# A change to a kernel

A Trainium2 kernel in raw Bass. Each change is traced through the code before it is run; then its result is given, and at the end why.

## The inputs

From the reference program:

~~~python
D_MODEL = 1024
BATCH = 1
SEQ = 512
DEPTH = 1
HEAD_DIM = 64
RWKV_HEADS = 4
RWKV_N = 64
RWKV_W = RWKV_HEADS * RWKV_N
RWKV_DECAY_RANK = 64
RWKV_AAA_RANK = 64
RWKV_GATE_RANK = 128
RWKV_LN_EPS = 64e-5
MLSTM_HEADS = 4
MLSTM_DV = 64
MLSTM_DK = 32
MLSTM_W = MLSTM_HEADS * MLSTM_DV
MLSTM_CONV = 4
MLSTM_CHUNK = 64
GATE_SOFTCAP = 15.0
SWA_Q_HEADS = 4
SWA_KV_HEADS = 2
SWA_WINDOW = 128
SWA_W = SWA_Q_HEADS * HEAD_DIM
SWA_KV_W = SWA_KV_HEADS * HEAD_DIM
FOX_HEADS = 4
FOX_W = FOX_HEADS * HEAD_DIM
ATTN_BLOCK = 128
REL_BUCKETS = 32
REL_MAX_DIST = 128
D_FF = 2816
FFN_CONV = 3
NORM_EPS = 1e-6
RWKV_SPLITS = (RWKV_W, RWKV_W, RWKV_W, RWKV_DECAY_RANK, RWKV_AAA_RANK, RWKV_GATE_RANK)
MLSTM_SPLITS = (2 * MLSTM_HEADS * MLSTM_DK, MLSTM_W, MLSTM_W, MLSTM_HEADS, MLSTM_HEADS)
SWA_SPLITS = (SWA_W, SWA_KV_W, SWA_KV_W)
FOX_SPLITS = (FOX_W, FOX_W, FOX_W, FOX_HEADS)
GROUP_SPLITS = (sum(RWKV_SPLITS), sum(MLSTM_SPLITS), sum(SWA_SPLITS), sum(FOX_SPLITS))
CHUNK = 64
def setup_inputs(seed=0):
    out = dict(first_inputs(seed))
    for name, value in second_inputs(seed + 1).items():
        if name != "x":
            out[name + "_2"] = value
    return out
def setup_inputs(seed=0):
    import zlib
    import numpy as np
    out = dict(_drawn_inputs(seed))
    spreads = {}
    factors = {'rwkv_w_up': 3.314,
     'rwkv_ln_b': 5.078,
     'mlstm_conv_b': 2.866,
     'mlstm_b_i': 8.0,
     'swa_sinks': 8.0,
     'ffn_conv_b': 4.006,
     'ffn1_norm_2': 8.0,
     'mix_norm_2': 3.45,
     'b_a_2': 61.751,
     'gla_out_norm_2': 64.0,
     'ffn2_norm_2': 31.92,
     'final_norm_2': 7.455}
    for name, (base, spread) in spreads.items():
        noise = np.random.default_rng([zlib.crc32(name.encode()), seed]).standard_normal(out[name].shape)
        drawn = base * np.exp(spread * noise) if base else spread * noise
        out[name] = jnp.asarray(drawn.astype(out[name].dtype))
    for name, factor in factors.items():
        out[name] = (out[name] * factor).astype(out[name].dtype)
    return out
~~~

## The kernel

This version passes the check below. Parts that the changes do not touch are left out, as marked.

~~~python
import math
from contextlib import ExitStack
import numpy as np
import concourse.bass as bass
from concourse import mybir
F = mybir.dt.float32
R = mybir.dt.float32r
ALU = mybir.AluOpType
ACT = mybir.ActivationFunctionType
AX = mybir.AxisListType
MUL, ADD, SUB, MAX, MIN = ALU.mult, ALU.add, ALU.subtract, ALU.max, ALU.min
T = 512
NEG = -1.0e30
class Queue:
    def __init__(self, nc, ctx, name):
        self.name = name
        self.sem = ctx.enter_context(nc.semaphore("s_" + name))
        self.items, self.n, self.passed = [], 0, {}
    def wait(self, *points):
        for d in points:
            if isinstance(d, list):
                self.wait(*d)
            elif d is not None and self.passed.get(id(d[0]), 0) < d[1]:
                self.passed[id(d[0])] = d[1]
                self.items.append((None, d[0], d[1]))
    def do(self, fn, *points):
        self.n += 1
        self.put(fn, self.sem, 1, *points)
        return (self.sem, self.n)
    def put(self, fn, sem, by, *points):
        self.wait(*points)
        self.items.append((fn, sem, by))
    def quiet(self, fn, *points):
        self.put(fn, None, 0, *points)
    def dma(self, fn, counter, *points):
        counter.n += 16
        self.put(fn, counter.sem, 16, *points)
        return (counter.sem, counter.n)
    def run(self, eng):
        for fn, sem, by in self.items:
            if fn is None:
                eng.wait_ge(sem, by)
            elif sem is None:
                fn(eng)
            else:
                fn(eng).then_inc(sem, by)
class Counter:
    def __init__(self, nc, ctx, name):
        self.sem, self.n = ctx.enter_context(nc.semaphore("d_" + name)), 0
class Bank:
    def __init__(self, nc, ctx, name):
        self.t = ctx.enter_context(nc.psum_tensor(name, [128, 512], F))
        self.free = None
class Banks:
    def __init__(self, banks):
        self.banks, self.i = banks, 0
    def next(self):
        b = self.banks[self.i % len(self.banks)]
        self.i += 1
        return b
class Prog:
    def __init__(self, nc, ctx):
        self.nc, self.ctx = nc, ctx
        self.pe = Queue(nc, ctx, "pe")
        self.av = Queue(nc, ctx, "act")
        self.dv = Queue(nc, ctx, "dve")
        self.po = Queue(nc, ctx, "pool")
        self.count = 0
    def sb(self, ctx, shape, dt=F):
        self.count += 1
        return ctx.enter_context(self.nc.sbuf_tensor(f"t{self.count}", list(shape), dt))
    def counter(self):
        self.count += 1
        return Counter(self.nc, self.ctx, f"c{self.count}")
    def act(self, out, in_, func, *deps, bias=0.0, scale=1.0, accum=None):
        return self.av.do(lambda e: e.activation(out, in_, func, bias=bias, scale=scale,
                                                 **({} if accum is None else {"accum_out": accum})), *deps)
    def copy(self, out, in_, *deps, q=None):
        if q is None or q is self.av:
            return self.av.do(lambda e: e.activation(out, in_, ACT.Copy), *deps)
        return q.do(lambda e: e.tensor_copy(out, in_), *deps)
    def tt(self, out, a, b, op, *deps, q=None):
        return (q or self.dv).do(lambda e: e.tensor_tensor(out, a, b, op), *deps)
    def ts(self, out, a, s1, s2, op0, op1, *deps, q=None):
        if s2 is None:
            return (q or self.dv).do(lambda e: e.tensor_scalar(out, a, s1, None, op0), *deps)
        return (q or self.dv).do(lambda e: e.tensor_scalar(out, a, s1, s2, op0, op1), *deps)
    def stt(self, out, a, s, b, op0, op1, *deps):
        return self.dv.do(lambda e: e.scalar_tensor_tensor(out=out, in0=a, scalar=s, in1=b, op0=op0, op1=op1), *deps)
    def reduce(self, out, in_, op, *deps):
        return self.dv.do(lambda e: e.tensor_reduce(out, in_, AX.X, op), *deps)
    def recip(self, out, in_, *deps):
        return self.dv.do(lambda e: e.reciprocal(out, in_), *deps)
    def scan(self, out, d0, d1, init, op0, op1, *deps):
        return self.dv.do(lambda e: e.tensor_tensor_scan(out, d0, d1, init, op0, op1), *deps)
    def mset(self, out, v, *deps, q=None):
        return (q or self.po).do(lambda e: e.memset(out, v), *deps)
    def mm(self, out, w, x, start, stop, *deps, last=False):
        fn = lambda e: e.matmul(out, w, x, start=start, stop=stop, skip_group_check=True)
        return self.pe.do(fn, *deps) if last else self.pe.quiet(fn, *deps)
    def tr(self, out, in_, ident, *deps, last=False):
        fn = lambda e: e.transpose(out, in_, ident)
        return self.pe.do(fn, *deps) if last else self.pe.quiet(fn, *deps)
RAW, CUT = 3, 5
class Stream:
    def __init__(self, p, ctx, units):
        sem = lambda n: ctx.enter_context(p.nc.semaphore(n))
        self.p, self.units = p, units
        self.raw = [p.sb(ctx, [128, 1024]) for _ in range(RAW)]
        self.hi = [p.sb(ctx, [128, 512], R) for _ in range(CUT)]
        self.lo = [p.sb(ctx, [128, 512], R) for _ in range(CUT)]
        self.s_load = [sem(f"s_load{n}") for n in range(RAW)]
        self.s_head, self.s_tail, self.s_used = sem("s_head"), sem("s_tail"), sem("s_used")
        self.pieces = [(u, h, min(h + 4, nk) - h) for u, (_, nk) in enumerate(units) for h in range(0, nk, 4)]
        self.cut = self.at = 0
    def loads(self, sp):
        cut = np.cumsum([(nk + 3) // 4 for _, nk in self.units])
        for u, (src, nk) in enumerate(self.units):
            if u >= RAW:
                sp.wait_ge(self.s_tail, int(cut[u - RAW]))
            sp.dma_start(self.raw[u % RAW][:, 0:nk * 128], src).then_inc(self.s_load[u % RAW], 16)
        for n in range(min(RAW, len(self.units))):
            sp.wait_ge(self.s_load[n], 16 * len(range(n, len(self.units), RAW)))
    def split(self, i):
        u, h, nk = self.pieces[i]
        raw = self.raw[u % RAW][:, h * 128:(h + nk) * 128]
        hi, lo = self.hi[i % CUT][:, 0:nk * 128], self.lo[i % CUT][:, 0:nk * 128]
        self.p.av.put(lambda e: e.activation(hi, raw, ACT.Copy), self.s_head, 1,
                         (self.s_load[u % RAW], 16 * (u // RAW + 1)), (self.s_used, i - CUT + 1))
        self.p.dv.put(lambda e: e.tensor_tensor(lo, raw, hi.bitcast(F), SUB), self.s_tail, 1,
                         (self.s_head, i + 1))
    def product(self, *args):
        g = self.parts(*args)
        while True:
            try:
                next(g)
            except StopIteration as end:
                return end.value
    def parts(self, out, units, xh, xl, *free):
# ... lines 140 to 142 left out
        while k < total:
# ... lines 144 to 146 left out
            i = self.at
            pe.wait((self.s_tail, i + 1), *free)
            nk = self.pieces[i][2]
            for j in range(nk):
                hi = self.hi[i % CUT][:, j * 128:j * 128 + 128]
                lo = self.lo[i % CUT][:, j * 128:j * 128 + 128]
                self.p.mm(out, hi, xh[k], k == 0, False, xl[k][1])
                self.p.mm(out, hi, xl[k][0], False, False)
                if j < nk - 1:
# ... lines 156 to 165 left out
def together(*gens):
    gens = list(gens)
    while gens:
        for g in list(gens):
            try:
                next(g)
            except StopIteration:
                gens.remove(g)
        yield
def drive(gens):
    gens = list(gens)
    while gens:
        for g in list(gens):
            try:
                next(g)
            except StopIteration:
                gens.remove(g)
VEC = ["norm_mix_pre", "norm_mix_post", "norm_ffn_pre", "norm_ffn_post", "rwkv_mu", "rwkv_w0", "rwkv_a0",
# ... lines 184 to 186 left out
WID = {"norm_mix_pre": 8, "norm_mix_post": 8, "norm_ffn_pre": 8, "norm_ffn_post": 8, "rwkv_mu": 8,
# ... lines 188 to 195 left out
NVEC = _at
CST = {"ident": 128, "ones": 128, "bones": 128,
# ... lines 198 to 204 left out
NCST = _at
CA = CPOS["m64"]
CB = CPOS["flip"]
# ... lines 208 to 211 left out
    def put(name, a, off=0):
        c[0:a.shape[0], CPOS[name] + off:CPOS[name] + off + a.shape[1]] = a
# ... lines 214 to 238 left out
def mixer1(p, A, bank, W, pk, cA, col, hH, hL, rB, state, rstd_of, tap):
    ident, ones, bones = (cA[:, CPOS[n]:CPOS[n] + 128] for n in ("ident", "ones", "bones"))
    HALF = [slice(0, 64), slice(64, 128)]
    def four(ap, w=128):
        return ap.rearrange("p (q t) -> p q t", q=4)
    def over(mask, n=4):
        return mask.unsqueeze(1).broadcast_to([128, n, 128])
    def run(xh, xl, fence, scratch, sq, acc):
        ctx = ExitStack()
        tile = lambda w=T: p.sb(ctx, [128, w])
        for q in (p.av, p.dv, p.po):
            q.wait(fence)
        cb = tile(CPOS["onehot"] - CB)
        ups = tile(512)
# ... lines 253 to 257 left out
        for q in (p.pe, p.av, p.dv, p.po):
            q.wait(cbt)
        C = {n: cb[:, CPOS[n] - CB:CPOS[n] - CB + CST[n]] for n in ("flip", "upS", "upI", "loM", "upM0", "neg",
                                                                      "reset128")}
# ... lines 262 to 268 left out
        part = p.ts(par[:, 12:14], pk[:, POS["rwkv_k_a"]:POS["rwkv_k_a"] + 2], -1.0, 1.0, MUL, ADD)
        p.av.wait(part)
        p.dv.wait(part)
        pb = Banks([bank[0], bank[1]])
        end, tok, used = {}, {}, {}
# ... lines 274 to 280 left out
        VX = tile(4 * 4 * 65)
        PP = tile(1280)
        O = [tile(256) for _ in range(2)]
        TR, UT, hb = tile(), tile(144), tile(1024)
        sm = tile(64)
        Y = {}
        ysf = [tile() for _ in range(4)]
        hl = [None] * 8
        slot = [0]
        def proj():
            def product():
                b = pb.next()
                m = yield from W.parts(b.t[:, :], 1, xh, xl, b.free)
                end["pe"] = m
                return b, m
            def plain(dst, *deps):
                b, m = yield from product()
                b.free = end["rB"] = t = p.tt(dst, b.t[:, :], rB[:, :], MUL, m, state["rB"], *deps)
                return t
            def halves(tiles, *deps):
                b, m = yield from product()
                for a in range(2):
                    t = p.stt(tiles[a][HALF[a], :], b.t[HALF[a], :], 0.125, rB[HALF[a], :], MUL, MUL, m,
                              state["rB"], *deps)
                b.free = end["rB"] = t
                return t
            def padded():
                b, m = yield from product()
                s = slot[0] = 1 - slot[0]
                b.free = end["rB"] = t = p.tt(zp[s][:, 3:], b.t[:, :], rB[:, :], MUL, m, state["rB"], zpf[s])
                return s, t
            def shifted(dst, i):
                s, t = yield from padded()
                a = p.act(dst[:, :], zp[s][:, 3:], ACT.Copy, t, scale=par[:, i:i + 1])
                zpf[s] = t = p.stt(dst[:, :], zp[s][:, 2:T + 2], col("rwkv_mu", i), dst[:, :], MUL, ADD, a)
                return t
# ... lines 317 to 377 left out
        P, PT = [sq[0], sq[1]], [acc, PP]
        pfree, tfree = list(state["sq"]), [state.get("acc_read"), None]
        ofree, count = [None, None], [0]
        def block(i, h, terms, width, vs, vt, v, dst, sink, *deps):
            b = ab.next()
            n = count[0] % 2
# ... lines 384 to 415 left out
        def turn(i, Yp, *deps):
            for c in range(2):
                m = p.tr(tb.t[:, 128 * c:128 * c + 128], O[i % 2][:, 128 * c:128 * c + 128], ident, tb.free,
                         *deps, last=c == 1)
            ofree[i % 2] = m
            for c in range(2):
                t = p.copy(Yp[c][:, 128 * i:128 * i + 128], tb.t[:, 128 * c:128 * c + 128], m)
            tb.free = t
            return t
        def tokens(src, dst, ready, *deps):
            for n in range(4):
                m = p.tr(tb.t[:, 128 * n:128 * n + 128], src[:, 128 * n:128 * n + 128], ident, ready, tb.free,
                         last=n == 3)
            t = dst(m)
            tb.free = t
            return t
        def attention():
# ... lines 433 to 467 left out
            H = hb
# ... lines 469 to 473 left out
            SV = VX[:, 0:T]
            vt = tokens(sv, lambda m: p.copy(SV, tb.t[:, :], m), tok["sv"])
            def swa_block(i, h):
                s0, width = (0, 128) if i == 0 else (128 * (i - 1), 256)
                kv = h // 2
                q = sqz[h % 2][kv][:, 128 * i:128 * i + 128]
                terms = [(q, sk[:, s0:s0 + width], 0, width),
                         (C["flip"], H[:, 256 * h + 256 - width:256 * h + 256], 0, width)]
                return block(i, h, terms, width, range(s0 // 128, i + 1), vt,
                             lambda n: SV[:, 128 * n + 64 * kv:128 * n + 64 * kv + 64],
                             O[i % 2], col("sinks", h), tok["sq", h % 2], tok["sk"], tH)
# ... lines 485 to 492 left out
            FV = VX[:, 0:1024].rearrange("p (n c) -> p n c", n=4)
# ... lines 494 to 496 left out
            def fox_block(i, h):
                j, a = h // 2, h % 2
                width = 128 * (i + 1)
                terms = [(fqz[j][a][:, 128 * i:128 * i + 128], fk[j][:, 0:width], 0, width),
                         (ident[:, 64 + h:65 + h].broadcast_to([128, 128]), TR[:, 0:width], 0, width),
                         (ident, C["neg"], width - 128, width)]
                return block(i, h, terms, width, range(i + 1), vt, lambda n: FV[:, n, 64 * h:64 * h + 64],
                             O[i % 2], None, tok["fq", j], tok["fk", j], tok["TR"])
# ... lines 505 to 512 left out
            VV = VX[:, :].rearrange("p (n h c) -> p n h c", n=4, h=4)
# ... lines 514 to 519 left out
            OM = hb[:, :].rearrange("p (n c) -> p n c", n=4)
            at = [0, 512, 896, 1152]
            GB, EE = sq[0], [sq[1], acc]
            ef, pf, gf = [foxed, foxed], [foxed] * 4, foxed
            nf = None
            for h in range(4):
# ... lines 526 to 530 left out
                for k in range(4):
                    w = T - 128 * k
                    E = EE[k % 2]
# ... lines 534 to 590 left out
        KK, RZ = [tile() for _ in range(2)], [tile() for _ in range(2)]
        Vt, Kt, Bt = tile(), tile(), tile()
        NT, QB, QK = tile(), tile(), tile()
        RS, SA, SS = tile(128), tile(128), tile(128)
        al = tile(4)
        def rwkv():
# ... lines 597 to 604 left out
            for j in range(2):
# ... lines 606 to 674 left out
                for g2 in range(2):
                    def masked(lhs, rhs, dst, mask):
                        b = rb.next()
                        for c in range(4):
                            n = slice(256 * g2 + 128 * (c // 2), 256 * g2 + 128 * (c // 2) + 128)
                            m = p.mm(b.t[:, 128 * c:128 * c + 128], lhs(c % 2)[:, n], rhs(c % 2)[:, n], True, True,
                                     b.free, *toks, last=c == 3)
                        b.free = t = p.tt(four(dst[:, :]), four(b.t[:, :]), over(mask), MUL, m, seq, prepped)
                        return t
# ... lines 684 to 725 left out
                    for nn in range(2):
# ... lines 727 to 739 left out
                        for a in range(2):
                            m = p.mm(b.t[:, 64 * a:64 * a + 64], TT[:, q[a]], RS[:, 64 * a:64 * a + 64], True, True,
                                     b.free, t, tTT, last=a == 1)
                        b.free = ts_ = p.copy(SA[:, :], b.t[:, 0:128], m, seq)
                        yield
                        if n < 3:
                            b = rb.next()
                            o = b.t[:, 0:128]
                            p.mm(o, Kt[:, ns], Vt[:, ns], True, False, b.free)
                            if n:
                                p.mm(o, ident, SS[:, :], False, False)
                            m = p.mm(o, Bt[:, ns], SA[:, :], False, True, ts_, last=True)
                            snew = (b, m)
                        by = rb.next()
                        for a in range(2):
                            o = by.t[HALF[a], 0:128]
                            hs = slice(64 * a, 64 * a + 64)
                            if n:
                                p.mm(o, SS[:, hs], RZ[a][:, ns], True, False, by.free)
                            p.mm(o, Vt[:, 128 * n + 64 * a:128 * n + 64 * a + 64], QK[:, q[a]], n == 0, False,
                                 by.free, tQ)
                            m = p.mm(o, SA[:, hs], QB[:, q[a]], False, True, tB, ts_, last=a == 1)
                        if n < 3:
                            b, ms_ = snew
                            b.free = sdone = p.ts(SS[:, :], b.t[:, 0:128], al[:, n:n + 1], None, MUL, None, ms_, m,
                                                  tal)
                        by.free = ty = p.copy(r[:, ns], by.t[:, 0:128], m, tr_)
                        seq = m
                        yield
                y, c1, c2 = r, tmp[6], tmp[0]
                b = rb.next()
                m = p.mm(b.t[:, :], bones, y[:, :], True, True, ty, b.free, last=True)
                b.free = t = p.stt(y[:, :], b.t[:, :], -1.0 / 64, y[:, :], MUL, ADD, m)
                s = p.act(c1[:, :], y[:, :], ACT.Square, t)
                yield
                b = rb.next()
                m = p.mm(b.t[:, :], bones, c1[:, :], True, True, s, b.free, last=True)
                b.free, x = rstd_of(b.t[:, :], 1.0 / 64, 64e-5, c1[:, :], m, s)
                x = p.tt(y[:, :], y[:, :], c1[:, :], MUL, x)
                x = p.ts(y[:, :], y[:, :], col("rwkv_ln_w", j), col("rwkv_ln_b", j), MUL, ADD, x)
                x = p.tt(y[:, :], y[:, :], v[:, :], ADD, x, tv2, q=p.po)
                yield
                b = rb.next()
                m = p.mm(b.t[:, :], ups[:, 256 + 128 * j:384 + 128 * j], gd[:, :], True, True, g, b.free, last=True)
                b.free = Y[j] = p.tt(y[:, :], b.t[:, :], y[:, :], MUL, m, x)
                old = [(q.sem, q.n) for q in (p.pe, p.dv, p.av, p.po)]
                while "proj" not in used:
                    yield
                hl[j] = split_tile(p, hH, hL, j, y[:, :], Y[j], used["proj"])
        drive([proj(), rwkv(), attention()])
        p.tap_y("y1", [rkv[0][0], rkv[1][0], mo[0], mo[1]] + ysf, [Y[k] for k in range(8)])
        ctx.close()
        return hl
    return run
def split_tile(p, hH, hL, k, src, *deps):
    a = p.copy(hH[k][:, :], src, *deps)
    return p.tt(hL[k][:, :], src, hH[k][:, :].bitcast(F), SUB, a)
def mixer2(p, A, bank, W, pk, cA, col, hH, hL, rB, state, rstd_of, tap):
    ident, ones = (cA[:, CPOS[n]:CPOS[n] + 128] for n in ("ident", "ones"))
    def run(xh, xl):
        ctx = ExitStack()
        tile = lambda w=T: p.sb(ctx, [128, w])
        m64 = tile(64)
        reset = tile(T)
        wa = tile(256)
        ld = p.counter()
        p.av.dma(lambda e: e.dma_start(m64[:, :], A["cst"][:, CPOS["m64"]:CPOS["m64"] + 64]), ld, state.get("x_pe"))
        p.av.dma(lambda e: e.dma_start(reset[:, :], A["cst"][:, CPOS["reset64"]:CPOS["reset64"] + T]), ld)
        small = p.av.dma(lambda e: e.dma_start(wa[0:16, :], A["w_a2_2"]), ld)
        z = [tile() for _ in range(13)]
        zt = [None] * 13
        Y = z[9:13] + [tile() for _ in range(4)]
# ... lines 812 to 817 left out
        def proj():
            def one(dst, *deps):
                b = pb.next()
                m = yield from W.parts(b.t[:, :], 1, xh, xl, b.free)
                b.free = t = p.tt(dst, b.t[:, :], rB[:, :], MUL, m, state["rB"], *deps)
                end["pe"], end["rB"] = m, t
                return t
# ... lines 825 to 845 left out
        hl = [None] * 8
        q, k, v, g = z[1:3], z[3:5], z[5:9], z[9:13]
        gb = Banks([bank[i] for i in (2, 3, 4, 5, 6)])
        B = [tile() for _ in range(2)]
        D = [tile() for _ in range(2)]
        E = [tile() for _ in range(2)]
        QX, QH = ([[tile() for _ in range(2)] for _ in range(2)] for _ in range(2))
        KH = k
        KX = [tile(2048) for _ in range(2)]
        PT = [tile(1024) for _ in range(2)]
        KT = [[tile() for _ in range(2)] for _ in range(2)]
        VT = [tile(), v[0], v[1], v[2]]
        S = KX
        dec = tile(16)
        def gla():
# ... lines 861 to 893 left out
                def decay(n, a0, a1, clamp):
                    d = p.tt(D4 if n == 0 else D[j][:, 0:8 * n].rearrange("p (c t) -> p c t", c=8), a0, a1, SUB,
                             Bt[j], dfree[j])
                    w = T if n == 0 else 8 * n
                    if clamp:
                        d = p.ts(D[j][:, 0:w], D[j][:, 0:w], 1280.0, None, MIN, None, d, q=p.po)
                    e = p.act(E[j][:, 0:w], D[j][:, 0:w], ACT.Exp, d, efree[j], scale=1.0 / 16)
                    dfree[j] = e
                    return e
# ... lines 903 to 959 left out
            for j in range(2):
                for c0 in (0, 4):
# ... lines 962 to 970 left out
                    for c in range(c0, min(c0 + 4, 7)):
                        inc = b.t[:, 128 * (c - c0):128 * (c - c0) + 128]
                        new = S[j][:, 128 * (c + 1):128 * (c + 1) + 128]
                        if c == 0:
                            st[j][1] = p.copy(new, inc, m, q=p.dv)
                        else:
                            st[j][c + 1] = p.stt(new, S[j][:, 128 * c:128 * c + 128],
                                                 dec[:, 8 * j + c:8 * j + c + 1], inc, MUL, ADD, m, st[j][c], dc[j])
                        b.free = st[j][c + 1]
                    yield
            ob = []
            for h in range(4):
                j, hh = h // 2, h % 2
                b = gb.next()
                for c in range(8):
                    o = b.t[:, 64 * c:64 * c + 64]
                    if c:
                        p.mm(o, S[j][:, 128 * c:128 * c + 128], QH[j][hh][:, 64 * c:64 * c + 64], True, False,
                             st[j][c], qh[j], b.free)
                    at = hh * 512 + 64 * c
                    m = p.mm(o, VT[h][:, 128 * (c // 2):128 * (c // 2) + 128], PT[j][:, at:at + 64], c == 0, True,
                             ptt[j], vtt[h], b.free, last=c == 7)
                qs = E[h % 2]
                a = p.act(qs[:, :], b.t[:, :], ACT.Square, m, efree[h % 2])
                b2 = gb.next() if h != 3 else bank[7]
                m2 = p.mm(b2.t[:, :], ones, qs[:, :], True, True, a, b2.free, last=True)
                efree[h % 2] = m2
                rs = D[h % 2]
                b2.free, t = rstd_of(b2.t[:, :], 1.0 / 128, 1e-6, rs[:, :], m2, dfree[h % 2])
                b.free = t = p.stt(B[h % 2][:, :], b.t[:, :], col("gla_out_norm_2"), rs[:, :], MUL, MUL, t,
                                   ob[h - 2] if h >= 2 else None)
                dfree[h % 2] = t
                ob.append(t)
                while zt[9 + h] is None:
                    yield
                sg = p.act(g[h][:, :], g[h][:, :], ACT.Silu, zt[9 + h])
                Yt[h] = p.tt(g[h][:, :], B[h % 2][:, :], g[h][:, :], MUL, t, sg, q=p.po)
                ob[h] = Yt[h]
                yield
        drive([proj(), gla()])
        for h in range(4):
            hl[h] = split_tile(p, hH, hL, h, Y[h][:, :], end["pe"], Yt[h])
        p.tap_y("y2", Y, Yt)
        ctx.close()
        return hl
    return run
def build(nc, A, out, stages=(1, 2, 3, 4, 5, 6), taps=None):
    with ExitStack() as ctx:
        p = Prog(nc, ctx)
        bank = [Bank(nc, ctx, f"bank{i}") for i in range(8)]
        def units_of(w, ks):
            n, _, k, _ = w.shape
            res = []
            for c in range(n):
                for k0 in range(0, k, ks):
                    k1 = min(k0 + ks, k)
                    res.append((w[c, :, k0:k1, :].rearrange("p k c -> p (k c)"), k1 - k0))
            return res
        def pairs(a, b):
            return [x for ab in zip(a, b) for x in ab]
# ... lines 1031 to 1036 left out
                 5: pairs(units_of(A["ffn2_w_gate_2"], 8), units_of(A["ffn2_w_up_2"], 8))
                 + units_of(A["ffn2_w_down_2"], 8), 6: []}
        units = [u for s in stages for u in order[s]]
        hH = [p.sb(ctx, [128, T], R) for _ in range(8)]
        hL = [p.sb(ctx, [128, T], R) for _ in range(8)]
        pk = p.sb(ctx, [128, NVEC])
        cA = p.sb(ctx, [128, CA])
        rB = p.sb(ctx, [128, T])
        sq = [p.sb(ctx, [128, T]) for _ in range(2)]
        acc = p.sb(ctx, [128, T])
        ident, ones, bones = (cA[:, CPOS[n]:CPOS[n] + 128] for n in ("ident", "ones", "bones"))
        scratch = nc.dram_tensor("bias_rows", (4, 384), F)
        small = p.counter()
        p.av.dma(lambda e: e.dma_start(pk[:, :], A["pk"]), small)
        have = p.av.dma(lambda e: e.dma_start(cA[:, :], A["cst"][:, 0:CA]), small)
        W = Stream(p, ctx, units)
        ldx = p.counter()
        xctx = ExitStack()
        xt = [p.sb(xctx, [128, T]) for _ in range(8)]
        xtok = [None] * 8
        for k in range(8):
            xtok[k] = p.av.dma(lambda e, k=k, t=xt[k]: e.dma_start(t[:, :], A["xt"][k * 128:(k + 1) * 128, :]), ldx)
        xtok = [xtok[7]] * 8
        def col(name, i=0, r=slice(0, 128)):
            return pk[r, POS[name] + i:POS[name] + i + 1]
        for q in (p.dv, p.av, p.po, p.pe):
            q.wait(have)
        state = {"rB": None, "h": [None] * 8, "acc": None, "sq": [None, None], "rbank": None}
        rR = []
        def square_in(k, src, *deps, n=8):
            s = sq[k % 2]
            a = p.act(s[:, :], src, ACT.Square, state["sq"][k % 2], *deps)
            if k == 0:
                state["acc"] = p.copy(acc[:, :], s[:, :], a, state["acc_read"] if "acc_read" in state else None, q=p.po)
            else:
                state["acc"] = p.tt(acc[:, :], acc[:, :], s[:, :], ADD, a, state["acc"], q=p.po)
            state["sq"][k % 2] = state["acc"]
            return a
        def rstd_of(psum, mean, eps, dst, ready, old, rows=slice(0, 128)):
            a = p.ts(dst, psum, mean, eps, MUL, ADD, ready, old)
            b = p.act(dst, dst, ACT.Ln, a)
            return a, p.act(dst, dst, ACT.Exp, b, scale=-0.5)
        def finish_norm(b):
            m = p.mm(b.t[:, :], ones, acc[:, :], True, True, state["acc"], b.free, last=True)
            state["acc_read"] = m
            b.free, state["rB"] = rstd_of(b.t[:, :], 1.0 / 1024, 1e-6, rB[:, :], m, state.get("rB_read"))
        def split_h(k, src, scale, *deps):
            a = p.act(hH[k][:, :], src, ACT.Copy, *deps, state["h"][k], scale=scale)
            b = p.stt(hL[k][:, :], src, scale, hH[k][:, :].bitcast(F), MUL, SUB, a)
            return (hL[k], b)
        def pre_norm(gain, b):
            hl = []
            for k in range(8):
                hl.append(split_h(k, xt[k][:, :], col(gain, k), xtok[k]))
                square_in(k, xt[k][:, :], xtok[k])
            finish_norm(b)
            return [hH[k][:, :] for k in range(8)], [(hL[k][:, :], hl[k][1]) for k in range(8)]
        def ffn(gain, conv, half, post):
            xh, xl = pre_norm(gain, bank[7])
            with ExitStack() as fx:
                fH = [p.sb(fx, [128, T], R) for _ in range(22)]
                fL = [p.sb(fx, [128, T], R) for _ in range(22)]
                fl = []
                tx = ExitStack()
                off = 2 if conv else 0
                ga = [p.sb(tx, [128, off + T]) for _ in range(2)]
                cc = [p.sb(tx, [128, T]) for _ in range(2)]
                uu = [p.sb(tx, [128, T]) for _ in range(2)]
                zero = [p.mset(g[:, 0:off], 0.0, state.get("x_pe")) for g in ga] if conv else [None, None]
                last = [[None] * 3, [None] * 3]
                for f in range(22):
                    s = f % 2
                    bg, bu = bank[2 * s], bank[2 * s + 1]
                    g, c, u = ga[s], cc[s], uu[s]
                    mg = W.product(bg.t[:, :], 1, xh, xl, bg.free)
                    tg = p.tt(g[:, off:], bg.t[:, :], rB[:, :], MUL, mg, state["rB"], last[s][0], zero[s])
                    bg.free = tg
                    if conv:
                        t1 = p.act(c[:, :], g[:, 2:], ACT.Identity, tg, last[s][1],
                                   scale=col("ffn_conv_w", 44 + f), bias=col("ffn_conv_b", f))
                        t2 = p.stt(c[:, :], g[:, 1:T + 1], col("ffn_conv_w", 22 + f), c[:, :], MUL, ADD, t1)
                        t3 = p.stt(c[:, :], g[:, 0:T], col("ffn_conv_w", f), c[:, :], MUL, ADD, t2)
                        last[s][0] = t3
                        t4 = p.act(c[:, :], c[:, :], ACT.Gelu_apprx_tanh, t3)
                    else:
                        t4 = p.act(c[:, :], g[:, :], ACT.Silu, tg, last[s][1])
                        last[s][0] = t4
                    mu = W.product(bu.t[:, :], 1, xh, xl, bu.free)
                    tu = p.tt(u[:, :], bu.t[:, :], rB[:, :], MUL, mu, last[s][2])
                    bu.free = tu
                    tf = p.tt(u[:, :], u[:, :], c[:, :], MUL, tu, t4, q=p.po)
                    th = p.copy(fH[f][:, :], u[:, :], tf)
                    tl = p.tt(fL[f][:, :], u[:, :], fH[f][:, :].bitcast(F), SUB, th, q=p.po)
                    last[s][1], last[s][2] = tf, tl
                    fl.append(tl)
                state["h"] = [mu] * 8
                state["rB_read"] = tu
                tx.close()
                yx = ExitStack()
                y = [p.sb(yx, [128, T]) for _ in range(8)] if post else None
                yt = []
                for n in range(8):
                    b = bank[4 + n % 2]
                    m = W.product(b.t[:, :], 3, [t[:, :] for t in fH],
                                  [(fL[i][:, :], fl[i]) for i in range(22)], b.free)
                    if post:
                        b.free = yt_n = p.copy(y[n][:, :], b.t[:, :], m)
                        square_in(n, y[n][:, :], yt_n)
                        yt.append(yt_n)
                    else:
                        b.free = xtok[n] = p.stt(xt[n][:, :], b.t[:, :], half, xt[n][:, :], MUL, ADD, m, xtok[n])
                state["x_pe"] = m
                if post:
                    add_post(post, y, yt, bank[6])
                yx.close()
        def add_post(post, y, yt, b):
            finish_norm(b)
            for n in range(8):
                a = p.stt(y[n][:, :], y[n][:, :], col(post, n), rB[:, :], MUL, MUL, yt[n], state["rB"])
                xtok[n] = p.tt(xt[n][:, :], xt[n][:, :], y[n][:, :], ADD, a, xtok[n], q=p.po)
            state["rB_read"] = a
        def project_out(post, hl):
            xh, xl = [t[:, :] for t in hH], [(hL[k][:, :], hl[k]) for k in range(8)]
            with ExitStack() as yx:
                y = [p.sb(yx, [128, T]) for _ in range(8)] if post else None
                yt = []
                for n in range(8):
                    b = bank[n % 2]
                    m = W.product(b.t[:, :], 1, xh, xl, b.free)
                    if post:
                        b.free = t = p.copy(y[n][:, :], b.t[:, :], m)
                        square_in(n, y[n][:, :], t)
                        yt.append(t)
                    else:
                        b.free = xtok[n] = p.tt(xt[n][:, :], b.t[:, :], xt[n][:, :], ADD, m, xtok[n])
                state["h"] = [m] * 8
                state["x_pe"] = m
                if post:
                    add_post(post, y, yt, bank[2])
        def done_all():
            return [(q.sem, q.n) for q in (p.pe, p.av, p.dv, p.po)]
        def tap(name, ap, tok):
            if taps is not None and name in taps:
                p.av.dma(lambda e: e.dma_start(taps[name], ap), ldx, tok)
        def tap_y(name, Y, Yt):
            if taps is not None and name in taps:
                tapc = p.counter()
                for k in range(8):
                    if Yt[k] is not None:
                        tok = p.av.dma(lambda e, k=k: e.dma_start(taps[name][k * 128:(k + 1) * 128, :], Y[k][:, :]),
                                       tapc, Yt[k])
                for q in (p.pe, p.av, p.dv, p.po):
                    q.wait(tok)
        p.tap_y = tap_y
        M1 = mixer1(p, A, bank, W, pk, cA, col, hH, hL, rB, state, rstd_of, tap)
        M2 = mixer2(p, A, bank, W, pk, cA, col, hH, hL, rB, state, rstd_of, tap)
        if 1 in stages:
            xh, xl = pre_norm("norm_mix_pre", bank[7])
            fence = done_all()
            xctx.close()
            hl = M1(xh, xl, fence, scratch, sq, acc)
            fence = done_all()
            xctx = ExitStack()
            xt[:] = [p.sb(xctx, [128, T]) for _ in range(8)]
            tok, reload = None, p.counter()
            for k in range(8):
                tok = p.av.dma(lambda e, k=k, t=xt[k]: e.dma_start(t[:, :], A["xt"][k * 128:(k + 1) * 128, :]),
                               reload, fence)
            xtok[:] = [tok] * 8
            for q in (p.av, p.dv, p.po):
                q.wait(fence)
            project_out("norm_mix_post", hl)
        if 2 in stages:
            ffn("norm_ffn_pre", True, None, "norm_ffn_post")
        if 3 in stages:
            ffn("ffn1_norm_2", False, 0.5, None)
        if 4 in stages:
            xh, xl = pre_norm("mix_norm_2", bank[7])
            hl = M2(xh, xl)
            project_out(None, hl)
        if 5 in stages:
            ffn("ffn2_norm_2", False, 0.5, None)
        if 6 in stages:
            for k in range(8):
                square_in(k, xt[k][:, :], xtok[k])
            finish_norm(bank[6])
            for k in range(8):
                xtok[k] = p.stt(xt[k][:, :], xt[k][:, :], col("final_norm_2", k), rB[:, :], MUL, MUL,
                                xtok[k], state["rB"])
        stored = p.counter()
        for k in range(8):
            last = p.av.dma(lambda e, k=k: e.dma_start(out[k * 128:(k + 1) * 128, :], xt[k][:, :]), stored, xtok[k])
        p.av.wait(last)
        xctx.close()
        block = ctx.enter_context(nc.Block())
        block.sync(W.loads)
        block.tensor(p.pe.run)
        block.vector(p.dv.run)
        block.scalar(p.av.run)
        block.gpsimd(p.po.run)
def blocks(w, columns=None):
    import numpy as np
    w = np.asarray(w)
    if columns is not None:
        wide = np.zeros((w.shape[0], len(columns)), w.dtype)
        at = np.array([i for i, c in enumerate(columns) if c >= 0])
        wide[:, at] = w[:, [c for c in columns if c >= 0]]
        w = wide
    k, n = w.shape
    return np.ascontiguousarray(w.reshape(k // 128, 128, n // 128, 128).transpose(2, 1, 0, 3))
def columns_1():
    def block(*starts, w=64):
        return [i for s in starts for i in range(s, s + w)]
    b, c, d = 1024, 1024 + 776, 1024 + 776 + 512
    gates = [-1] * 128
    for h in range(4):
        gates[h] = b + 768 + h
        gates[32 + h] = b + 772 + h
        gates[64 + h] = d + 768 + h
    return (block(768, 896, 0, 256, 512, w=128) + gates + block(c, c + 128, c + 64, c + 192)
            + block(c + 256, c + 384, w=128) + block(128, 384, 640, w=128) + block(d, w=768) + block(b, w=768))
def columns_2():
    cols = [1536 + i for i in range(16)] + [-1] * 112 + list(range(0, 1536))
    for i in range(4):
        for base in (1552, 2576, 2064):
            cols += list(range(base + 128 * i, base + 128 * i + 128))
    return cols
def arrays(inputs):
# ... lines 1265 to 1267 left out
    def put(name, a):
        a = np.asarray(a).reshape(-1, 128).T
        vec[:, POS[name]:POS[name] + a.shape[1]] = a
# ... lines 1271 to 1289 left out
def kernel(**inputs):
# ... lines 1291 to 1295 left out
    data, A = {}, {}
    for name, a in arrays(inputs).items():
        data[f"in_{name}"] = a
        A[name] = nc.dram_tensor(f"in_{name}", a.shape, _mybir.dt.from_np(a.dtype), kind="ExternalInput").ap()
    out = nc.dram_tensor("out_xt", (1024, 512), _mybir.dt.float32, kind="ExternalOutput").ap()
# ... lines 1301 to 1304 left out
~~~

## The check

Each version is built for the chip and then run in the instruction-level simulator with its race detector on. The run must end, and the outputs must be finite and agree with the reference within bounds. A version can fail by a data race, a semaphore race, a deadlock, NaN or inf, wrong values, a read of memory that it has not written, or a refusal by the build. The simulator fills memory that was never written with NaN and refuses most reads of bytes that still belong to an earlier tile.

## Change 1, to the kernel above

~~~diff
--- before.py
+++ after.py
@@ -113,9 +113,11 @@
         self.s_head, self.s_tail, self.s_used = sem("s_head"), sem("s_tail"), sem("s_used")
         self.pieces = [(u, h, min(h + 4, nk) - h) for u, (_, nk) in enumerate(units) for h in range(0, nk, 4)]
         self.cut = self.at = 0
-    def loads(self, sp):
+    def loads(self, sp, others):
         cut = np.cumsum([(nk + 3) // 4 for _, nk in self.units])
         for u, (src, nk) in enumerate(self.units):
+            if u == 1:
+                others(sp)
             if u >= RAW:
                 sp.wait_ge(self.s_tail, int(cut[u - RAW]))
             sp.dma_start(self.raw[u % RAW][:, 0:nk * 128], src).then_inc(self.s_load[u % RAW], 16)
@@ -774,7 +776,7 @@
                 yield
                 b = rb.next()
                 m = p.mm(b.t[:, :], bones, c1[:, :], True, True, s, b.free, last=True)
-                b.free, x = rstd_of(b.t[:, :], 1.0 / 64, 64e-5, c1[:, :], m, s)
+                b.free, x = rstd_of(b.t[:, :], 1.0 / 64, p.eps[:, 1:2], c1[:, :], m, s)
                 x = p.tt(y[:, :], y[:, :], c1[:, :], MUL, x)
                 x = p.ts(y[:, :], y[:, :], col("rwkv_ln_w", j), col("rwkv_ln_b", j), MUL, ADD, x)
                 x = p.tt(y[:, :], y[:, :], v[:, :], ADD, x, tv2, q=p.po)
@@ -996,7 +998,7 @@
                 m2 = p.mm(b2.t[:, :], ones, qs[:, :], True, True, a, b2.free, last=True)
                 efree[h % 2] = m2
                 rs = D[h % 2]
-                b2.free, t = rstd_of(b2.t[:, :], 1.0 / 128, 1e-6, rs[:, :], m2, dfree[h % 2])
+                b2.free, t = rstd_of(b2.t[:, :], 1.0 / 128, p.eps[:, 0:1], rs[:, :], m2, dfree[h % 2])
                 b.free = t = p.stt(B[h % 2][:, :], b.t[:, :], col("gla_out_norm_2"), rs[:, :], MUL, MUL, t,
                                    ob[h - 2] if h >= 2 else None)
                 dfree[h % 2] = t
@@ -1043,55 +1045,65 @@
         cA = p.sb(ctx, [128, CA])
         rB = p.sb(ctx, [128, T])
         sq = [p.sb(ctx, [128, T]) for _ in range(2)]
-        acc = p.sb(ctx, [128, T])
+        acc, acc2 = p.sb(ctx, [128, T]), p.sb(ctx, [128, T])
+        eps = p.sb(ctx, [128, 3])
         ident, ones, bones = (cA[:, CPOS[n]:CPOS[n] + 128] for n in ("ident", "ones", "bones"))
         scratch = nc.dram_tensor("bias_rows", (4, 384), F)
         small = p.counter()
         p.av.dma(lambda e: e.dma_start(pk[:, :], A["pk"]), small)
         have = p.av.dma(lambda e: e.dma_start(cA[:, :], A["cst"][:, 0:CA]), small)
         W = Stream(p, ctx, units)
-        ldx = p.counter()
+        ldx = [p.counter() for _ in range(8)]
         xctx = ExitStack()
         xt = [p.sb(xctx, [128, T]) for _ in range(8)]
-        xtok = [None] * 8
-        for k in range(8):
-            xtok[k] = p.av.dma(lambda e, k=k, t=xt[k]: e.dma_start(t[:, :], A["xt"][k * 128:(k + 1) * 128, :]), ldx)
-        xtok = [xtok[7]] * 8
+        first = list(xt)
+        def load_x(sp):
+            for k in range(8):
+                sp.dma_start(first[k][:, :], A["xt"][k * 128:(k + 1) * 128, :]).then_inc(ldx[k].sem, 16)
+        xtok = [(c.sem, 16) for c in ldx]
         def col(name, i=0, r=slice(0, 128)):
             return pk[r, POS[name] + i:POS[name] + i + 1]
         for q in (p.dv, p.av, p.po, p.pe):
             q.wait(have)
+        p.mset(eps[:, 0:1], 1e-6)
+        p.av.wait(p.mset(eps[:, 1:2], 64e-5))
         state = {"rB": None, "h": [None] * 8, "acc": None, "sq": [None, None], "rbank": None}
         rR = []
-        def square_in(k, src, *deps, n=8):
+        def square_in(k, src, *deps):
+            q, sum_, last = (p.dv, acc2, "acc2") if k % 2 else (p.po, acc, "acc")
+            if k < 2:
+                a = state[last] = p.act(sum_[:, :], src, ACT.Square, state.get("acc_read"), *deps)
+                return a
             s = sq[k % 2]
             a = p.act(s[:, :], src, ACT.Square, state["sq"][k % 2], *deps)
-            if k == 0:
-                state["acc"] = p.copy(acc[:, :], s[:, :], a, state["acc_read"] if "acc_read" in state else None, q=p.po)
-            else:
-                state["acc"] = p.tt(acc[:, :], acc[:, :], s[:, :], ADD, a, state["acc"], q=p.po)
-            state["sq"][k % 2] = state["acc"]
+            state[last] = state["sq"][k % 2] = p.tt(sum_[:, :], sum_[:, :], s[:, :], ADD, a, state[last], q=q)
             return a
-        def rstd_of(psum, mean, eps, dst, ready, old, rows=slice(0, 128)):
-            a = p.ts(dst, psum, mean, eps, MUL, ADD, ready, old)
-            b = p.act(dst, dst, ACT.Ln, a)
-            return a, p.act(dst, dst, ACT.Exp, b, scale=-0.5)
+        def rstd_of(psum, mean, eps_, dst, ready, old):
+            a = p.act(dst, psum, ACT.Ln, ready, old, scale=mean, bias=eps_)
+            return a, p.act(dst, dst, ACT.Exp, a, scale=-0.5)
         def finish_norm(b):
-            m = p.mm(b.t[:, :], ones, acc[:, :], True, True, state["acc"], b.free, last=True)
+            p.act(eps[:, 2:3], eps[:, 0:1], ACT.Ln)
+            p.mm(b.t[:, :], ones, acc[:, :], True, False, state["acc"], b.free)
+            m = p.mm(b.t[:, :], ones, acc2[:, :], False, True, state["acc2"], last=True)
             state["acc_read"] = m
-            b.free, state["rB"] = rstd_of(b.t[:, :], 1.0 / 1024, 1e-6, rB[:, :], m, state.get("rB_read"))
-        def split_h(k, src, scale, *deps):
-            a = p.act(hH[k][:, :], src, ACT.Copy, *deps, state["h"][k], scale=scale)
-            b = p.stt(hL[k][:, :], src, scale, hH[k][:, :].bitcast(F), MUL, SUB, a)
-            return (hL[k], b)
+            b.free, state["rB"] = rstd_of(b.t[:, :], 1.0 / 1024, eps[:, 0:1], rB[:, :], m, state.get("rB_read"))
+        def head(k, gain):
+            return p.act(hH[k][:, :], xt[k][:, :], ACT.Copy, xtok[k], state["h"][k], scale=col(gain, k))
+        def tail(k, gain, a):
+            return p.stt(hL[k][:, :], xt[k][:, :], col(gain, k), hH[k][:, :].bitcast(F), MUL, SUB, a)
         def pre_norm(gain, b):
-            hl = []
             for k in range(8):
-                hl.append(split_h(k, xt[k][:, :], col(gain, k), xtok[k]))
-                square_in(k, xt[k][:, :], xtok[k])
+                if made[k] is None:
+                    made[k] = tail(k, gain, head(k, gain))
+            for k in range(8):
+                if not squared[k]:
+                    square_in(k, xt[k][:, :], xtok[k])
             finish_norm(b)
-            return [hH[k][:, :] for k in range(8)], [(hL[k][:, :], hl[k][1]) for k in range(8)]
-        def ffn(gain, conv, half, post):
+            hl = list(made)
+            made[:], squared[:] = [None] * 8, [False] * 8
+            return [hH[k][:, :] for k in range(8)], [(hL[k][:, :], hl[k]) for k in range(8)]
+        made, squared = [None] * 8, [False] * 8
+        def ffn(gain, conv, half, post, then):
             xh, xl = pre_norm(gain, bank[7])
             with ExitStack() as fx:
                 fH = [p.sb(fx, [128, T], R) for _ in range(22)]
@@ -1140,22 +1152,31 @@
                     m = W.product(b.t[:, :], 3, [t[:, :] for t in fH],
                                   [(fL[i][:, :], fl[i]) for i in range(22)], b.free)
                     if post:
-                        b.free = yt_n = p.copy(y[n][:, :], b.t[:, :], m)
-                        square_in(n, y[n][:, :], yt_n)
-                        yt.append(yt_n)
+                        square_in(n, b.t[:, :], m)
+                        b.free = t = p.act(y[n][:, :], b.t[:, :], ACT.Copy, m, scale=col(post, n))
+                        yt.append(t)
                     else:
                         b.free = xtok[n] = p.stt(xt[n][:, :], b.t[:, :], half, xt[n][:, :], MUL, ADD, m, xtok[n])
+                        if then:
+                            made[n] = tail(n, then, head(n, then))
+                        square_in(n, xt[n][:, :], xtok[n])
+                        squared[n] = True
                 state["x_pe"] = m
                 if post:
-                    add_post(post, y, yt, bank[6])
+                    add_post(then, y, yt, bank[6])
                 yx.close()
-        def add_post(post, y, yt, b):
+        def add_post(then, y, yt, b):
             finish_norm(b)
+            heads = []
             for n in range(8):
-                a = p.stt(y[n][:, :], y[n][:, :], col(post, n), rB[:, :], MUL, MUL, yt[n], state["rB"])
-                xtok[n] = p.tt(xt[n][:, :], xt[n][:, :], y[n][:, :], ADD, a, xtok[n], q=p.po)
+                a = p.tt(y[n][:, :], y[n][:, :], rB[:, :], MUL, yt[n], state["rB"])
+                xtok[n] = p.tt(xt[n][:, :], xt[n][:, :], y[n][:, :], ADD, a, xtok[n], q=p.dv if n % 4 == 0 else p.po)
+                heads.append(head(n, then))
+                if n:
+                    made[n - 1] = tail(n - 1, then, heads[n - 1])
+            made[7] = tail(7, then, heads[7])
             state["rB_read"] = a
-        def project_out(post, hl):
+        def project_out(post, hl, then):
             xh, xl = [t[:, :] for t in hH], [(hL[k][:, :], hl[k]) for k in range(8)]
             with ExitStack() as yx:
                 y = [p.sb(yx, [128, T]) for _ in range(8)] if post else None
@@ -1164,20 +1185,22 @@
                     b = bank[n % 2]
                     m = W.product(b.t[:, :], 1, xh, xl, b.free)
                     if post:
-                        b.free = t = p.copy(y[n][:, :], b.t[:, :], m)
-                        square_in(n, y[n][:, :], t)
+                        square_in(n, b.t[:, :], m)
+                        b.free = t = p.act(y[n][:, :], b.t[:, :], ACT.Copy, m, scale=col(post, n))
                         yt.append(t)
                     else:
                         b.free = xtok[n] = p.tt(xt[n][:, :], b.t[:, :], xt[n][:, :], ADD, m, xtok[n])
-                state["h"] = [m] * 8
+                        square_in(n, xt[n][:, :], xtok[n])
+                        squared[n] = True
+                state["h"] = [(m[0], m[1] - 1)] * 4 + [m] * 4
                 state["x_pe"] = m
                 if post:
-                    add_post(post, y, yt, bank[2])
+                    add_post(then, y, yt, bank[2])
         def done_all():
             return [(q.sem, q.n) for q in (p.pe, p.av, p.dv, p.po)]
         def tap(name, ap, tok):
             if taps is not None and name in taps:
-                p.av.dma(lambda e: e.dma_start(taps[name], ap), ldx, tok)
+                p.av.dma(lambda e: e.dma_start(taps[name], ap), p.counter(), tok)
         def tap_y(name, Y, Yt):
             if taps is not None and name in taps:
                 tapc = p.counter()
@@ -1190,6 +1213,7 @@
         p.tap_y = tap_y
         M1 = mixer1(p, A, bank, W, pk, cA, col, hH, hL, rB, state, rstd_of, tap)
         M2 = mixer2(p, A, bank, W, pk, cA, col, hH, hL, rB, state, rstd_of, tap)
+        p.eps = eps
         if 1 in stages:
             xh, xl = pre_norm("norm_mix_pre", bank[7])
             fence = done_all()
@@ -1205,20 +1229,21 @@
             xtok[:] = [tok] * 8
             for q in (p.av, p.dv, p.po):
                 q.wait(fence)
-            project_out("norm_mix_post", hl)
+            project_out("norm_mix_post", hl, "norm_ffn_pre")
         if 2 in stages:
-            ffn("norm_ffn_pre", True, None, "norm_ffn_post")
+            ffn("norm_ffn_pre", True, None, "norm_ffn_post", "ffn1_norm_2")
         if 3 in stages:
-            ffn("ffn1_norm_2", False, 0.5, None)
+            ffn("ffn1_norm_2", False, 0.5, None, "mix_norm_2")
         if 4 in stages:
             xh, xl = pre_norm("mix_norm_2", bank[7])
             hl = M2(xh, xl)
-            project_out(None, hl)
+            project_out(None, hl, "ffn2_norm_2")
         if 5 in stages:
-            ffn("ffn2_norm_2", False, 0.5, None)
+            ffn("ffn2_norm_2", False, 0.5, None, None)
         if 6 in stages:
             for k in range(8):
-                square_in(k, xt[k][:, :], xtok[k])
+                if not squared[k]:
+                    square_in(k, xt[k][:, :], xtok[k])
             finish_norm(bank[6])
             for k in range(8):
                 xtok[k] = p.stt(xt[k][:, :], xt[k][:, :], col("final_norm_2", k), rB[:, :], MUL, MUL,
@@ -1229,7 +1254,7 @@
         p.av.wait(last)
         xctx.close()
         block = ctx.enter_context(nc.Block())
-        block.sync(W.loads)
+        block.sync(lambda sp: W.loads(sp, load_x))
         block.tensor(p.pe.run)
         block.vector(p.dv.run)
         block.scalar(p.av.run)
~~~

### Trace

1. Hunks, in diff order.
- `loads(self, sp, others)`: calls `others(sp)` at `u == 1` on the SP queue.
- mixer1 `rstd_of`: eps becomes the operand `p.eps[:, 1:2]`; it touches `c1` and one `rb` bank.
- mixer2 `rstd_of`: `p.eps[:, 0:1]`; it touches `D[h % 2]` and a `gb` bank or bank 7.
- Allocation: `acc2` [128,512] and `eps` [128,3]; eight counters `ldx`; `load_x` on SP; two memsets.
- `square_in`: k of 0 and 1 square straight into `acc`/`acc2`; even k sums on Pool, odd k on Vector.
- `rstd_of`: the Vector step is removed; Ln on ACT reads PSUM with scale and bias.
- `finish_norm`: a dummy Ln into `eps[:, 2:3]` and a two-matmul group.
- `split_h` becomes `head`/`tail`; lists `made` and `squared`.
- `ffn`, `add_post`, `project_out`: the post gain moves into the ACT copy; the next norm's heads are made early; `state["h"]` uses `m[1] - 1`.
- `tap` gets its own counter, `p.eps = eps` is set, the stage calls pass `then`, stage 6 skips finished squares.

2. SP loads. Order: unit 0 into `raw[0]`, eight x tiles, unit 1, unit 2, then unit 3 behind `s_tail`. The x loads wait on nothing, so no cycle arises. Does the late `xt[:] = ...` make `load_x` write the reloaded tiles? `first = list(xt)` is taken before that, so it names the original eight. Each tile has its own semaphore with one DMA of 16, and `xtok[k] = (c.sem, 16)` waits for the full count, as the Trainium skill's DMA page asks. `head(k)` waits for `xtok[k]` for all eight before `xctx.close()`; `tail` follows through `a`. mixer1 reuses the bytes behind `q.wait(fence)`, which counts those ACT and Vector operations.

3. `eps`. Pool counts 1 and 2 come from the memsets, and `p.av.wait(...)` waits for 2, which both increments must supply. ACT alone reads the columns. `p.eps` is assigned after `mixer1(...)` returns its `run`, but before `M1(...)` calls it. Column 2 is written again at every `finish_norm`; between two such writes ACT waits on its own count in `p.act(dst, dst, ACT.Exp, a, ...)`, so the write pair is ordered. No one reads column 2. The bias is a [128,1] SBUF pointer operand, which ACTIVATE takes. Ln(1e-6) is finite.

4. `square_in`, by hand. k=0: ACT writes `acc` after `acc_read`. k=1: ACT writes `acc2` after the same token. k=2: ACT writes `sq[0]`, Pool adds after it and after `state["acc"]`, the k=0 ACT token. k=3: Vector likewise with `acc2`, `sq[1]`. k=6 and k=7 leave the final tokens; `sq` reuse waits for the add that read it. Does `acc_read` cover both sums? It is the second matmul's token, and the tensor engine page states that matmuls complete in program order, so the first is covered too. mixer1 uses `acc` and `sq` as scratch; the reuse after it lies behind the second `fence` on av, dv and po.

5. `finish_norm` group. The first matmul has start True, the second start False, adjacent on PE in one bank with all 512 columns. The PSUM bits are cleared then set, and the second adds. The first waits for `b.free`, and the second follows it in order.

6. `rstd_of` changes writer from Vector to ACT, so old Vector readers of `dst` need a wait. For `rB`: in `ffn`, `rB_read = tu`, after every `tg`. In `add_post`, `rB_read = a`, the last Vector read. After M1, av has waited for the fence. After M2, the proj reads of `rB` precede the Vector `xtok` additions, and the ACT squares wait for those. In mixer1, `c1` was written by ACT Square `s` and read by `m`; both are waited for. In mixer2, `D[h % 2]` waits for `dfree`, either the decay Exp or the later `stt` that read `rs`. The banks' `free` now carries the Ln token, the only PSUM reader. Other `rstd_of` calls, if any, lie in left-out lines (gla, constants), and nothing is claimed for them.

7. Post path. `square_in(n, b.t, m)` then an ACT copy of the same bank, both ACT reads. `b.free = t` is the later ACT token, and ACT is strict FIFO. The squares are of unscaled y and the copy applies `col(post, n)`; `y*rB` in `add_post` gives the same product as before.

8. `add_post` queues. n=0: Vector multiply, Vector add into xt0, ACT head0. n=1: Vector multiply, Pool add, head1, tail0 on Vector. n=4: Vector add again, tail3. n=7: Pool add, head7, tail6, then tail7. Each wait looks back: tail(n-1) needs head(n-1), which needs an addition issued earlier that needs an earlier multiply. There is no cycle. Is xt still being read when added to? `a` waits for `rB`, an ACT token later than the prior heads and squares; tails sit on Vector before `a`.

9. Early heads in the stage 3 down loop. `head(n)` overwrites `hH[n]` while PE runs the down product. That product reads `fH`/`fL`, and `state["h"] = [mu] * 8` was set before the loop, so all gate/up reads of `hH` are over. `tail` overwrites `hL[n]` after the head, hence after `mu` too. xt[n] is read after `xtok[n]`.

10. Which increment is `(m[0], m[1] - 1)`? The end of `parts` is left out, so the counter behind `m` is not visible. Is the relaxed wait needed? With a post gain, heads follow `rB`, hence all products. Without one, av has already run `square_in(7, ..., xtok[7])`, and that addition waited for the final `m`. The next `head(0)` is behind it on ACT, so `hH` is free whatever the lower count means.

11. Flags. Stage 2 leaves `made` full and `squared` False, so stage 3 squares xt anew. Stage 3 leaves both full for stage 4, and `pre_norm` copies `made`, then resets. Stage 4 sets only `squared`, so heads are built in stage 5 with `ffn2_norm_2`. Stage 5 has `then` None and sets `squared`; stage 6 skips squares and normalises. Gains match the following calls each time.

12. Reuse after `yx.close()`. The y tiles are read by Pool and Vector additions; stage 3's `ga` writes wait for `rB`, which depends on squares of all eight new xt. Stage 1's y lies under later `fH` tiles, written after the same kind of chain. The stage 2 `ga` memset is ahead of that chain but about 88 KiB further on, in bytes covered by Pool's fence wait.

13. Space. Growth is 2 KiB plus a small tile. Ffn with y: 32768+2048+4096+4096+16384+12288+20480+90112+16384 = 198656 bytes, plus `pk` and `cA`, whose widths are left out. Mixer1's total cannot be formed.

14. Weighing. No fault was found. The riskiest access is the relaxed `hH` overwrite, closed by `square_in(n, xt[n][:, :], xtok[n])` ahead of it on ACT; next is the ACT write of `rB`, closed by `rB_read` and the fences. Residual risk is mixer1's space and unseen `rstd_of` callers. The forecast is a pass.

Verdict before the run: it passes the check (chance of passing: 82 in 100).

### Result

The version passed the check.

## Why change 1 passed

A near version failed with a data race:

~~~text
RaceCondition: Single-core race (core 0)
READ(t24) without proper synchronization with prior op WRITE(t24) which is Activation instruction #19, but this READ is only synchronized with Activation instructions through #18.
Prior Instruction I-12018 : ACT Activation out=[dt.float32@t24_set:[[2, 128], [1, 1]]] in=[dt.float32@t24_set:[[2, 128], [1, 1]], 0, 1, 0] func=ActivationFunctionType.Copy  update:S[s_act]++1
Current Instruction I-12020 : ACT Activation wait:S[s_pe]>=1 out=[dt.float32@t19_set:[[512, 128], [1, 512]]] in=[dt.float32@bank7_set:[[512, 128], [1, 512]], dt.float32@t24_set:[[2, 128], [1, 1]], 0.0009765625, 0] func=ActivationFunctionType.Ln  update:S[s_act]++1
~~~

From that version to this one:

~~~diff
--- before.py
+++ after.py
@@ -1047,5 +1047,5 @@
         sq = [p.sb(ctx, [128, T]) for _ in range(2)]
         acc, acc2 = p.sb(ctx, [128, T]), p.sb(ctx, [128, T])
-        eps = p.sb(ctx, [128, 2])
+        eps = p.sb(ctx, [128, 3])
         ident, ones, bones = (cA[:, CPOS[n]:CPOS[n] + 128] for n in ("ident", "ones", "bones"))
         scratch = nc.dram_tensor("bias_rows", (4, 384), F)
@@ -1083,5 +1083,5 @@
             return a, p.act(dst, dst, ACT.Exp, a, scale=-0.5)
         def finish_norm(b):
-            p.act(eps[:, 0:1], eps[:, 0:1], ACT.Copy)
+            p.act(eps[:, 2:3], eps[:, 0:1], ACT.Ln)
             p.mm(b.t[:, :], ones, acc[:, :], True, False, state["acc"], b.free)
             m = p.mm(b.t[:, :], ones, acc2[:, :], False, True, state["acc2"], last=True)
~~~

The easiest place to break was the small ACT operation at the head of `finish_norm`, next to the Ln that takes `eps[:, 0:1]` as its bias. The passing line `p.act(eps[:, 2:3], eps[:, 0:1], ACT.Ln)` only reads column 0 and writes column 2, which no printed line reads. Column 0 is written once, by a Pool memset, and `p.av.wait(p.mset(eps[:, 1:2], 64e-5))` orders both memsets before ACT reads.

The near version wrote column 0 in place: `p.act(eps[:, 0:1], eps[:, 0:1], ACT.Copy)`. The message names that pair: I-12018 writes t24, and I-12020 reads t24 as the bias of the `bank7` Ln. I-12020 waits only for `S[s_pe]>=1`, which orders ACT through #18, while the Copy is #19.

The deciding rule comes from the message: queue order on ACT does not order a write before a later read. The skill page on VectorE agrees, reporting a ScalarE accumulator output read stale as the next operation's `scale`. Here the Copy rewrites the value already held, so a stale read on a chip would likely return the same number (not run).

Widening `eps` from 2 to 3 columns gives the write its own place.

The trace in hindsight. The forecast was right. Step 3 decided it: memsets waited for, column 2 unread, and repeated writes of it ordered by the wait on `a` before Exp. It did not spell out the same-queue write-then-read hazard that an in-place write would create, and step 14 ranked the `hH` overwrite as riskiest instead.

Step 13's sum recounts to 198656 bytes, though `eps` is not among its terms. The pass settles its open space doubt for the build, and the doubt about unseen `rstd_of` callers for the simulator.

Steps 6, 10 and 13 rested partly on left-out lines and said so.

To carry over. When a change adds a throwaway ACT operation beside one that takes a pointer bias, check that its output column is read by no later operation lacking a wait on it, even on the same queue and even if the value is unchanged.
